# A change to a kernel

A Trainium2 kernel in raw Bass. Each change is traced through the code before it is run; then its result is given, and at the end why.

## The inputs

From the reference program:

~~~python
D_MODEL = 2048
BATCH = 1
SEQ = 256
DEPTH = 2
CHUNK = 64
N_MIXERS = 2
Q_BLOCK = 128
MLA_HEADS = 16
QK_NOPE = 128
QK_ROPE = 64
V_HEAD = 128
Q_LORA = 512
KV_LORA = 512
ROPE_THETA = 10000.0
MLA_QK = QK_NOPE + QK_ROPE
MLA_WIDTH = MLA_HEADS * V_HEAD
MLA_IN = Q_LORA + KV_LORA + QK_ROPE + MLA_WIDTH
ML_HEADS = 8
ML_QK = 128
ML_V = 256
ML_QK_WIDTH = ML_HEADS * ML_QK
ML_WIDTH = ML_HEADS * ML_V
CONV_W = 4
ML_IN = 2 * ML_QK_WIDTH + 2 * ML_WIDTH + 2 * ML_HEADS + ML_WIDTH
ALPHA = (2 * DEPTH) ** 0.25
BETA = (8 * DEPTH) ** -0.25
EPS = 1e-6
N_A_LAYERS = DEPTH // 2
N_B_LAYERS = DEPTH - N_A_LAYERS
HG_KDIM = 128
HG_HEADS = D_MODEL // HG_KDIM
HG_VDIM = D_MODEL // HG_HEADS
HG_FDIM = HG_HEADS * HG_KDIM
HG_BLOCK = CHUNK // 4
FOX_HDIM = 128
FOX_HEADS = D_MODEL // FOX_HDIM
FORGET_BIAS_INIT = 2.0
_drawn_inputs = setup_inputs
def setup_inputs(seed=0):
    out = dict(first_inputs(seed))
    for name, value in second_inputs(seed + 1).items():
        if name != "x":
            out[name + "_2"] = value
    return out
def setup_inputs(seed=0):
    import zlib
    import numpy as np
    out = dict(_drawn_inputs(seed))
    spreads = {}
    factors = {'mla_q_norm': 8.0,
     'mla_kv_norm': 8.0,
     'ml_conv_b': 3.538,
     'ml_head_norm': 8.0,
     'a_out_norm_w_2': 4.509,
     'kv_norm_w_2': 4.888,
     'kv_f_bias_2': 2.694,
     'k_norm_w_2': 8.0,
     'b_norm_w_2': 4.725,
     'b_q_norm_w_2': 8.0,
     'b_out_norm_w_2': 6.076}
    for name, (base, spread) in spreads.items():
        noise = np.random.default_rng([zlib.crc32(name.encode()), seed]).standard_normal(out[name].shape)
        drawn = base * np.exp(spread * noise) if base else spread * noise
        out[name] = __import__('jax').numpy.asarray(drawn.astype(out[name].dtype))
    for name, factor in factors.items():
        out[name] = (out[name] * factor).astype(out[name].dtype)
    return out
~~~

## The kernel

This version passes the check below. Parts that the changes do not touch are left out, as marked.

~~~python
from contextlib import ExitStack
import numpy as np
import concourse.bass as bass
from concourse import mybir
F32 = mybir.dt.float32
F32R = mybir.dt.float32r
I32 = mybir.dt.int32
U8 = mybir.dt.uint8
ALU = mybir.AluOpType
ACT = mybir.ActivationFunctionType
AX = mybir.AxisListType.X
P = 128
T = 256
TB = T // P
D = 2048
# ... lines 16 to 33 left out
class Own:
    def __init__(self, eng, sem):
        self.eng, self.sem, self.n = eng, sem, 0
        self.it, self.per = 0, 0
    def mark(self, ins):
        ins.then_inc(self.sem, 1)
        self.n += 1
    def sync(self):
        self.eng.wait_ge(self.sem, self.n + self.it * self.per)
    def then(self, ins):
        self.mark(ins)
        self.sync()
    def enter(self, it, per):
        self.it, self.per, self.start = it, per, self.n
# ... lines 48 to 51 left out
        self.it, self.per = 0, 0
def build(nc, a, out):
    with ExitStack() as ctx:
        sb = lambda name, shape, dt=F32: ctx.enter_context(nc.sbuf_tensor(name, shape, dt))
        sem = lambda name: ctx.enter_context(nc.semaphore(name))
        x_res = sb("x_res", [P, TB, D])
# ... lines 58 to 60 left out
        TA = (sb("ta_hi", [P, KT, T], F32R), sb("ta_lo", [P, KT, T], F32R))
        TBf = (sb("tb_hi", [P, KT, T], F32R), sb("tb_lo", [P, KT, T], F32R))
        ident = sb("ident", [P, P])
        ones = sb("ones", [P, T])
        colA = sb("colA", [P, NA_ROWS])
        colB = sb("colB", [P, NB_ROWS])
        colC = sb("colC", [P, NC_ROWS])
        tmpT = sb("tmpT", [P, 2, COLS])
        bstat = sb("bstat", [P, TB, 4, 6])
        mv = sb("mv", [P, TB, 2])
        nrm = sb("nrm", [P, TB, 4])
        sm = sb("sm", [P, 64])
# ... lines 73 to 79 stand in the diff
        arena = sb("arena", [P, ARENA])
        acc = ctx.enter_context(nc.psum_tensor("acc", [P, 2, TB, COLS], F32))
        ps = ctx.enter_context(nc.psum_tensor("ps", [P, 4, COLS], F32))
        ps2 = lambda b: ps[:, b:b + 2, :].rearrange("p a n -> p (a n)")
# ... lines 84 to 101 left out
        out_b1 = sem("out_b1")
# ... lines 103 to 106 left out
        pool_own, act_own, dve_own = sem("pool_own"), sem("act_own"), sem("dve_own")
# ... lines 108 to 117 left out
        nrm_a, nrm_v, xn_ok = sem("nrm_a"), sem("nrm_v"), sem("xn_ok")
# ... lines 119 to 124 left out
        def first(it):
            return isinstance(it, int) and it == 0
# ... lines 127 to 146 left out
        UNIT, TILE = {}, {}
# ... lines 148 to 182 left out
        PHD = {p[0]: p for p in PH}
        def high(act, name, p, it=0):
# ... lines 185 to 191 left out
        def low(dve, name, p, it=0):
# ... lines 193 to 198 left out
        def products(pe, name, p, src, it=0, blocks=(0, 1), ahead=lambda k: None):
            tiles = PHD[name][1]
            k, q = places(tiles)[p]
            w, kt, nu, n, tt = tiles[k][4], tiles[k][1], units(tiles), UNIT[name] + p, TILE[name] + k
# ... lines 203 to 206 left out
            if w <= NARROW:
                for j in range(KT):
                    ahead(j)
                    o = acc[0:w, tt % 2, 0, 0:T]
                    hi, lo, kk = src(k, j)
# ... lines 212 to 217 left out
            for j in range(KU):
                for b in blocks:
                    o = acc[:, tt % 2, b, 0:w]
                    hi, lo, kk = src(k, q + j)
                    xh, xl = hi[:, kk, b * P:(b + 1) * P], lo[:, kk, b * P:(b + 1) * P]
                    wh, wl = whi[:, n % SPLIT, j, 0:w], wlo[:, n % SPLIT, j, 0:w]
                    first, end = q + j == 0, q + j == kt - 1
# ... lines 225 to 243 left out
        def tile_done(eng, name, k, it=0):
            tiles = PHD[name][1]
            eng.wait_ge(w_used, UNIT[name] + ends(name)[k] + 1 + units(tiles) * it)
        def result(name, k, b, rows):
            w, bank = PHD[name][1][k][4], (TILE[name] + k) % 2
            return acc[0:rows, bank, 0, b * P:(b + 1) * P] if w <= NARROW else acc[:, bank, b, 0:w]
        def evac_act(act, name, k, dst, it=0):
            tile_done(act, name, k, it)
            nc.scalar.activation(dst, result(name, k, 0, dst.shape[0]), ACT.Copy).then_inc(out_b0, 1)
        def evac_dve(dve, name, k, dst, it=0):
# ... lines 254 to 256 left out
            nc.vector.tensor_copy(dst, result(name, k, 1, dst.shape[0])).then_inc(out_b1, 1)
        def landed(eng, name, k, it=0):
            n = TILE[name] + k + 1
            eng.wait_ge(out_b0, n + len(PHD[name][1]) * it)
            eng.wait_ge(out_b1, n + len(PHD[name][1]) * it)
# ... lines 262 to 268 left out
        def step(eng, split, evac, name, p, it=0, prev=None):
# ... lines 270 to 272 left out
            for k, e in enumerate(ends(name)):
                if p == (FIRST_L2 if name == "l2" and k == 0 and first(it) else e + LAG):
                    evac(name, k, it)
        def finish(evac, name, it=0):
            for p, k in sorted(carried(name).items()):
                evac(name, k, it)
# ... lines 279 to 290 stand in the diff
            c = cnt.n
            if weighted:
                act.wait_ge(tr_tmp, cnt.w + 1)
                src = tmpT[:, cnt.w % 2, :].rearrange("p (k t) -> p k t", t=P)
                cnt.w += 1
            else:
                act.wait_ge(tr_pe, c + 1)
                src = ps[:, c % 4, :].rearrange("p (k t) -> p k t", t=P)
            nc.scalar.activation(dst, src, ACT.Copy).then_inc(tr_hi, 1)
            cnt.n += 1
        def turn_dve(dve, cnt, dst_hi, dst_lo, col=None):
            c = cnt.n
            bank = ps[:, c % 4, :].rearrange("p (k t) -> p k t", t=P)
            if col is not None:
                dve.wait_ge(tr_pe, c + 1)
                src = tmpT[:, cnt.w % 2, :].rearrange("p (k t) -> p k t", t=P)
# ... lines 307 to 309 left out
            else:
                src = bank
            dve.wait_ge(tr_hi, c + 1)
            nc.vector.tensor_tensor(dst_lo, src, dst_hi.bitcast(F32), ALU.subtract).then_inc(tr_lo, 1)
# ... lines 314 to 349 left out
        def ln_lo(dve, cnt, b, q):
            dve.wait_ge(tr_hi, cnt.n + 1)
            nc.vector.tensor_tensor(ta_bank(1, b, q), ln_turned(q),
                                    ta_bank(0, b, q).bitcast(F32), ALU.subtract).then_inc(tr_lo, 1)
            cnt.n += 1
        A = Carve()
        lat = A(2 * TB * LORA)
        cq = lat.rearrange("p (b n) -> p b n", b=TB)
        ez, og0 = [v.rearrange("p (b n) -> p b n", b=TB) for v in (lat[:, 0:1024], lat[:, 1024:2048])]
        krT, cos, sin = A(T), A(TB, 32), A(TB, 32)
        qw1 = A(TB * 2 * QH)
# ... lines 361 to 363 left out
        qw = [A(TB, 2 * QH), qw1.rearrange("p (b n) -> p b n", b=TB)]
        kvw = [A(TB, 512) for _ in range(2)]
# ... lines 366 to 372 stand in the diff
        A = Carve()
        A.at = 4 * D
        hn = A(TB, D)
        lnw, lnb = arena[:, 0:D], arena[:, D:2 * D]
        def sems(layer, names):
            return {n: sem(f"l{layer}_{n}") for n in names.split()}
        l0 = sems(0,
# ... lines 380 to 385 stand in the diff
            def scores(self, pe, g, hh):
                c, w = 4 * g + hh, hh % 2
# ... lines 388 to 395 left out
            def mask_max(self, dve, own, g, hh):
# ... lines 397 to 401 left out
                nc.vector.scalar_tensor_tensor(s, ps[:, w, 0:384], self.scale, self.mask[:], ALU.mult,
                                               ALU.add).then_inc(self.l["msk"], 1)
# ... lines 404 to 472 left out
        def DST(name, k, b, it, eng):
            return [dst_l0, dst_l1, dst_l2, dst_l3][int(name[1])](name, k, b, it)
# ... lines 475 to 498 left out
        def spread(n, nu, first=0):
# ... lines 500 to 506 left out
        A = Carve()
        ow, zw1 = A(TB, 4 * MV), A(TB, COLS)
        arg = A(2, 384)
        A.at = 2 * D
# ... lines 511 to 544 left out
        def free_l1(eng, name, k, it):
# ... lines 546 to 550 left out
            if k < 2:
                if s > 0:
                    eng.wait_ge(l1["og"], 8 * s)
# ... lines 554 to 566 left out
            return min(at + LAG, 63)
        def out1_src(k, q):
            return TBf[0], TBf[1], q
# ... lines 570 to 581 stand in the diff
            if k < 2:
                if not first(it):
                    eng.wait_ge(l2["tf"], it)
            elif k == 2:
                if not first(it):
                    eng.wait_ge(l2["pv"], it)
            else:
                if not first(it):
                    eng.wait_ge(l2["ogp"], TB * it)
        L2_AT = {"turn": 16, "decay": 18, "diag": 21, "level": [23, 25, 27, 29, 31, 33, 35, 37], "gate": 38, "pv": 39,
                 "norm": 39, "back": 42}
        L2_OWN, L3_OWN = 4, 4
        def group(first, g, n=4):
# ... lines 595 to 599 left out
        A = Carve()
# ... lines 601 to 647 left out
        def _(sp):
            for b in range(TB):
                sp.dma_start(x_res[:, b, :], a["x"][0, b * P:(b + 1) * P, :]).then_inc(x_in[b], 16)
            def load(name, p, it=0):
                tiles = PHD[name][1]
                k, q = places(tiles)[p]
                view, kt, c0, step, w = tiles[k]
# ... lines 655 to 675 left out
        def _(pool):
            own = Own(pool, pool_own)
            own.then(nc.gpsimd.memset(ident[:], 0.0))
            nc.gpsimd.affine_select(out=ident[:], in_=ident[:], compare_op=ALU.not_equal, fill=1.0, base=0,
                                    pattern=[[-1, P]], channel_multiplier=1).then_inc(ident_ok, 1)
# ... lines 681 to 691 left out
            for i, k in enumerate(("a_norm_w_2", "a_out_norm_w_2", "kv_norm_w_2", "b_norm_w_2", "b_out_norm_w_2")):
                v = a[k] if len(a[k].shape) == 2 else a[k].rearrange("(o n) -> o n", o=1)
                pool.dma_start(stage_rows[16 * i:16 * i + 16, 1, :],
                               v.rearrange("o (k p) -> (o k) p", p=P)).then_inc(par_in, 16)
            pool.dma_start(stage_rows[80:81, 1, :], a["k_norm_w_2"].rearrange("(o n) -> o n", o=1)).then_inc(par_in, 16)
            pool.dma_start(stage_rows[81:82, 1, :], a["b_q_norm_w_2"]).then_inc(par_in, 16)
            pool.dma_start(stage_rows[0:32, 2, :], a["ln_w"].rearrange("l (k p) -> (l k) p", p=P)).then_inc(par_in, 16)
            pool.dma_start(stage_rows[32:64, 2, :], a["ln_b"].rearrange("l (k p) -> (l k) p", p=P)).then_inc(par_in, 16)
            with nc.allow_non_contiguous_dma(reason="256 positions"):
                pool.dma_start(posi[:], a["positions"].rearrange("o (b p) -> p (o b)", p=P)).then_inc(bias_in, 16)
            with nc.allow_non_contiguous_dma(reason="two columns of 16"):
# ... lines 703 to 710 stand in the diff
                f = float(np.float32(THETA) ** (-np.float32(2 * i) / np.float32(ROPE)))
                own.mark(nc.gpsimd.memset(invf[:, i:i + 1], f))
# ... lines 713 to 726 stand in the diff
            own.mark(nc.gpsimd.memset(cin[:, :, 0:PAD], 0.0))
            own.mark(nc.gpsimd.memset(mask[:], 0.0))
            own.mark(nc.gpsimd.memset(vw[:, :, :, MV:VW], 1.0))
            own.sync()
            for part in (slice(0, P), slice(T, 384)):
                nc.gpsimd.affine_select(out=mask[:, part], in_=mask[:, part], compare_op=ALU.is_ge, fill=NEG, base=0,
                                        pattern=[[-1, P]], channel_multiplier=1).then_inc(l1["pads"], 1)
            for c in range(H1):
                pool.wait_ge(l1["ex"], c + 1)
                for part in (slice(0, P), slice(T, 384)):
# ... lines 737 to 742 stand in the diff
            turn = Turn()
            def turn_x(dst, weighted, b):
                for q in range(4):
# ... lines 746 to 751 left out
            def rstd(v, lnv, r):
                own.then(nc.scalar.activation(lnv, v, ACT.Ln))
                return nc.scalar.activation(r, lnv, ACT.Exp, scale=-0.5)
            def evac(name, k, it=0):
# ... lines 756 to 758 left out
                if name in SCALED:
                    tile_done(act, name, k, it)
                    act.wait_ge(nrm_a, SCALED[name])
                    nc.scalar.activation(DST(name, k, 0, it, act), result(name, k, 0, P), ACT.Copy,
                                         scale=nrm[:, 0, 2:3]).then_inc(out_b0, 1)
# ... lines 764 to 800 left out
            def l0_side(s, p, at):
# ... lines 802 to 818 left out
                def back():
# ... lines 820 to 862 left out
            def ln_change(n, name):
                c = turn.n
                affine = lambda b, q: ln_affine_act(act, own, n, c + 4 * b + q, q)
                hi = lambda b, q: ln_hi(act, own, turn, b, q)
# ... lines 867 to 895 left out
            def gates_c():
                act.wait_ge(l1["g_pe2"], 1)
                act.wait_ge(l1["g_col"], 1)
                nc.scalar.activation(emcol, ps[:, 3, 16:32].rearrange("p (b h) -> p b h", b=TB), ACT.Exp,
                                     scale=-1.0).then_inc(l1["g_col"], 1)
# ... lines 901 to 989 left out
            def stream_scale(b):
                act.wait_ge(tr_src, 2 + b + 1)
                own.then(nc.scalar.activation(hn[:, b, :], x_res[:, b, :], ACT.Square, accum_out=nrm[:, b, 3:4]))
                own.then(nc.scalar.activation(nrm[:, b, 1:2], nrm[:, b, 3:4], ACT.Ln, scale=1.0 / D, bias=eps_col))
                nc.scalar.activation(nrm[:, b, 2:3], nrm[:, b, 1:2], ACT.Exp, scale=-0.5).then_inc(nrm_a, 1)
# ... lines 995 to 1001 stand in the diff
                    nc.scalar.activation(dT[:, 0, :], dT[:, 0, :], ACT.Ln, bias=1.0).then_inc(l2["lf"], 1)
                def gate():
                    landed(act, "l2", 3, g)
                    act.wait_ge(l2["lv"], 8 + 8 * g)
                    e = qx.rearrange("p a n -> p (a n)")
                    nc.scalar.activation(e, gw2.rearrange("p b n -> p (b n)"), ACT.Exp, scale=-1.0).then_inc(l2["ge"], 1)
                    act.wait_ge(l2["ge"], 1 + 3 * g)
                    nc.scalar.activation(e, e, ACT.Ln, bias=1.0).then_inc(l2["ge"], 1)
# ... lines 1010 to 1017 stand in the diff
                def decays(j):
                    if j > 7:
                        return
                    h = P >> j
                    act.wait_ge(l2["df"], j + 1 + 8 * g)
# ... lines 1023 to 1029 stand in the diff
                        nc.scalar.activation(dT[:, 0, b * COLS:(b + 1) * COLS], ps[:, b, :],
                                             ACT.Square).then_inc(l2["sq"], 1)
                    act.wait_ge(l2["v"], 1 + g)
                    nc.scalar.activation(sm[:, 40:48], sm[:, 32:40], ACT.Ln).then_inc(l2["rs"], 1)
                    act.wait_ge(l2["rs"], 1 + 2 * g)
                    nc.scalar.activation(sm[:, 48:56], sm[:, 40:48], ACT.Exp, scale=-0.5).then_inc(l2["rs"], 1)
                def back():
                    for b in range(TB):
                        act.wait_ge(l2["tmp"], b + 1 + TB * g)
                        nc.scalar.activation(heads_of(TBf[0], g, b), tmpT[:, b, :].rearrange("p (k t) -> p k t", t=P),
                                             ACT.Copy).then_inc(l2["hi"], 1)
# ... lines 1041 to 1090 left out
            def kv_side(g, p):
# ... lines 1092 to 1095 left out
                def keys():
                    act.wait_ge(l3["kt"], g + 1)
                    act.wait_ge(l3["f_ok"], 2)
                    nc.scalar.activation(kT3[:, group(0, g), :].rearrange("p h t -> p (h t)"), ps2(0), ACT.Copy,
                                         scale=colB[:, 80:81]).then_inc(l3["kT"], 1)
# ... lines 1101 to 1118 left out
            def q_side(g, u):
# ... lines 1120 to 1124 left out
                def turned():
                    act.wait_ge(l3["qt"], g + 1)
                    nc.scalar.activation(qT3.rearrange("p h t -> p (h t)"), ps2(0), ACT.Copy,
                                         scale=sm[:, 56:57]).then_inc(l3["qT"], 1)
# ... lines 1129 to 1144 left out
                def back():
# ... lines 1146 to 1187 left out
        def _(dve):
# ... lines 1189 to 1231 left out
            def last_residual(name, b):
# ... lines 1233 to 1237 left out
                nc.vector.scalar_tensor_tensor(x_res[:, b, 3 * COLS:], x_res[:, b, 3 * COLS:],
                                               ALPHA if RES[name] < 2 else 1.0, acc[:, n % 2, b, :],
                                               ALU.mult, ALU.add).then_inc((out_b0, out_b1)[b], 1)
            def last_stats(name, b):
                dve.wait_ge((out_b0, out_b1)[b], TILE[name] + 4)
                nc.vector.bn_stats(bstat[:, b, 3, :], x_res[:, b, 3 * COLS:]).then_inc(x_done, 1)
            def residual(name, k):
                al = ALPHA if RES[name] < 2 else 1.0
                c = slice(k * COLS, (k + 1) * COLS)
                for b, done in enumerate((out_b0, out_b1)):
# ... lines 1248 to 1251 left out
                    nc.vector.scalar_tensor_tensor(x_res[:, b, c], x_res[:, b, c], al,
                                                   acc[:, (TILE[name] + k) % 2, b, :],
                                                   ALU.mult, ALU.add).then_inc(done, 1)
                    if RES[name] < 3 and k == 3:
                        dve.wait_ge(done, TILE[name] + k + 1)
                        nc.vector.bn_stats(bstat[:, b, k, :], x_res[:, b, c]).then_inc(x_done, 1)
                if RES[name] < 3 and k < 3:
                    for b, done in enumerate((out_b0, out_b1)):
                        dve.wait_ge(done, TILE[name] + k + 1)
                        nc.vector.bn_stats(bstat[:, b, k, :], x_res[:, b, c]).then_inc(x_done, 1)
            def evac(name, k, it=0):
# ... lines 1263 to 1268 stand in the diff
                    nc.vector.tensor_scalar(DST(name, k, 1, it, dve), result(name, k, 1, P), nrm[:, 1, 2:3], None,
                                            ALU.mult).then_inc(out_b1, 1)
                    return
                evac_dve(dve, name, k, DST(name, k, 1, it, dve), it)
            def statistics(n):
                dve.wait_ge(x_done, 8 * (n + 1))
                for b in range(TB):
                    own.mark(nc.vector.bn_aggr(mv[:, b, :], bstat[:, b, :, :].rearrange("p k s -> p (k s)")))
# ... lines 1277 to 1283 left out
            def ln_scale(n, b, q0, q1):
                c = quarter(q0, q1)
                dve.wait_ge(nrm_a, 2 * n + b + 1)
                nc.vector.tensor_scalar(x_res[:, b, c], x_res[:, b, c], mv[:, b, 0:1], nrm[:, b, 2:3],
                                        ALU.subtract, ALU.mult).then_inc(xn_ok, 1)
            def ln_stream(n, i):
                pieces = [(b, q) for b in range(TB) for q in range(4)]
                half = len(pieces) // 2
                if i == 0:
                    dve.wait_ge(lnp_in, 32 * (n + 1))
                    dve.wait_ge(xn_ok, 4 * n + 4)
# ... lines 1295 to 1337 left out
            def l0_side(s, p, at):
# ... lines 1339 to 1362 left out
                def back():
# ... lines 1364 to 1407 left out
            def ln_change(n, done, name):
                c = turn.n
                affine = lambda b, q: ln_affine_dve(dve, turn, n, c + 4 * b + q, q)
                lo = lambda b, q: ln_lo(dve, turn, b, q)
# ... lines 1412 to 1579 left out
                    l1_side(s, p)
            for p in range(length("l1_out")):
                step(dve, low, evac, "l1_out", p, 0, ("l1_1", 0))
# ... lines 1583 to 1589 stand in the diff
                    own.then(nc.vector.tensor_scalar(dT[:, 0, :], f, -1.0, None, ALU.mult))
                    nc.vector.tensor_tensor(dT[:, 0, :], dT[:, 0, :], f, ALU.min).then_inc(l2["nf"], 1)
                    own.mark(nc.vector.tensor_scalar(dT[:, 1, :], f, 0.0, None, ALU.min))
                def decay():
                    f = ps2(2)
                    own.sync()
# ... lines 1596 to 1606 stand in the diff
                    nc.vector.tensor_tensor(gw, gw, e, ALU.mult).then_inc(l2["gs"], 1)
                def distance(j):
                    if j > 7:
                        return
# ... lines 1611 to 1635 stand in the diff
                    dve.wait_ge(l2["dg"], 1 + g)
                    nc.vector.tensor_tensor(aT, ps2(0).rearrange("p (n t) -> p n t", t=P),
                                            ident[:].unsqueeze(1).to_broadcast([P, 8,
                                                                                P]), ALU.mult).then_inc(l2["at"], 1)
                    scale(0)
                def level(j):
                    h = P >> j
                    scale(j + 1)
                    dve.wait_ge(l2["lv"], j + 1 + 8 * g)
                    if j == 0:
                        nc.vector.tensor_copy(a01.rearrange("p h t -> p (h t)"), ps[:, 2, :]).then_inc(l2["sel"], 1)
                    else:
# ... lines 1648 to 1659 stand in the diff
                    nc.vector.tensor_reduce(sm[:, 32:40], dT[:, 0, :].rearrange("p (n d) -> p n d", d=HD), AX,
                                            ALU.add).then_inc(l2["ss"], 1)
                    dve.wait_ge(l2["ss"], 1 + g)
                    nc.vector.tensor_scalar(sm[:, 32:40], sm[:, 32:40], 1.0 / HD, EPS, ALU.mult,
                                            ALU.add).then_inc(l2["v"], 1)
                    dve.wait_ge(l2["rs"], 2 + 2 * g)
                    for b in range(TB):
                        nc.vector.tensor_tensor(dT[:, 1, b * COLS:(b + 1) * COLS].rearrange("p (h d) -> p h d", d=HD),
                                                ps[:, b, :].rearrange("p (h d) -> p h d", d=HD),
                                                sm[:, 48 + 4 * b:52 + 4 * b].unsqueeze(2).to_broadcast([P, 4, HD]),
                                                ALU.mult).then_inc(l2["on"], 1)
                    dve.wait_ge(l2["on"], 2 + 2 * g)
                    dve.wait_ge(l2["gs"], 1 + g)
                    gw = gw2.rearrange("p b n -> p (b n)")
                    nc.vector.tensor_tensor(gw, gw, dT[:, 1, :], ALU.mult).then_inc(l2["og"], 1)
                def back():
                    for b in range(TB):
                        t = tmpT[:, b, :].rearrange("p (k t) -> p k t", t=P)
                        dve.wait_ge(l2["ogp"], b + 1 + TB * g)
                        nc.vector.tensor_tensor(t, ps[:, 2 + b, :].rearrange("p (k t) -> p k t", t=P),
                                                colB[:,
                                                     group(16,
                                                           g)].unsqueeze(2).to_broadcast([P, 4,
                                                                                          P]), ALU.mult).then_inc(l2["tmp"], 1)
# ... lines 1684 to 1795 left out
            def q_side(g, u):
# ... lines 1797 to 1806 left out
                    nc.vector.tensor_tensor(gw3[:, b, :], gw3[:, b, :], tmpT[:, 0, :], ALU.mult).then_inc(l3["gs"], 1)
                def post():
# ... lines 1809 to 1811 left out
                    flat = lambda v: v.rearrange("p b n -> p (b n)")
                    nc.vector.tensor_tensor(flat(o3), flat(gw3), flat(o3), ALU.mult).then_inc(l3["og"], 1)
                def back():
# ... lines 1815 to 1863 left out
                step(dve, low, evac, "l3_out", p, 0, ("l3_q", 3))
                q_side(3, p + length("l3_q"))
            finish(evac, "l3_out")
# ... lines 1867 to 1874 stand in the diff
                for q in range(4):
                    turn_block(x_res, b, q)
# ... lines 1877 to 1880 left out
            for p in range(SPLIT, length("l0_in")):
                products(pe, "l0_in", p, in_src)
                if p == 8:
                    pe.wait_ge(par_in, 16 * 14)
                    nc.tensor.transpose(ps[:, 0, T:T + NC_ROWS], stage_rows[0:NC_ROWS, 2, :],
                                        ident[0:NC_ROWS, 0:NC_ROWS])
                    nc.tensor.transpose(ps[:, 0, 0:NA_ROWS], stage_rows[0:NA_ROWS, 0, :], ident[0:NA_ROWS, 0:NA_ROWS])
                    nc.tensor.transpose(ps[:, 0, P:P + NB_ROWS], stage_rows[0:NB_ROWS, 1, :],
                                        ident[0:NB_ROWS, 0:NB_ROWS]).then_inc(col_pe, 1)
# ... lines 1890 to 1908 left out
            def l0_side(s, p, at):
# ... lines 1910 to 1935 left out
                def back():
# ... lines 1937 to 1976 left out
            for p in range(length("l0_out") - SPLIT):
# ... lines 1978 to 1980 left out
                    pe.wait_ge(tr_lo, 20)
                products(pe, "l0_out", p, out0_src)
# ... lines 1983 to 1989 stand in the diff
                new = lambda b, p: products(pe, name, p, in_src, 0, (b,))
                for i in range(SPLIT):
# ... lines 1992 to 2106 left out
            def l2_side(g, u):
                def turned():
                    landed(pe, "l2", 1, g)
# ... lines 2110 to 2141 stand in the diff
                    landed(pe, "l2", 2, g)
# ... lines 2143 to 2158 stand in the diff
                if u == L2_AT["diag"]:
                    diag()
# ... lines 2161 to 2163 left out
                if u == L2_AT["pv"]:
                    values()
                if u == L2_AT["back"]:
                    back()
            for p in range(SPLIT, length("l2")):
# ... lines 2169 to 2174 stand in the diff
                    products(pe, "l2", p, in_src, it)
                    l2_side(it - 1, p + length("l2"))
                    l2_side(it, p)
            for p in range(length("l2_out") - SPLIT):
                if p == 0:
                    pe.wait_ge(l2["lo"], 6)
                if p == 12:
                    pe.wait_ge(l2["lo"], 8)
# ... lines 2183 to 2231 left out
            def q_side(g, u):
# ... lines 2233 to 2243 left out
                def back():
# ... lines 2245 to 2307 left out
~~~

## The check

Each version is built for the chip and then run in the instruction-level simulator with its race detector on. The run must end, and the outputs must be finite and agree with the reference within bounds. A version can fail by a data race, a semaphore race, a deadlock, NaN or inf, wrong values, a read of memory that it has not written, or a refusal by the build. The simulator fills memory that was never written with NaN and refuses most reads of bytes that still belong to an earlier tile. The race detector takes semaphore waits and drains, with what follows from them, as order. Queue order serves between TensorE's matmuls and transposes, except in the row-tile case below; on another engine it does not order a compute instruction's write after an earlier compute instruction's read, whatever the distance. It also counts as data races, when nothing orders them, two engines on one PSUM bank and 32-partition quadrant, reads included; two matmuls from different row tiles of one tiling mode into one bank and quadrant; and two Pool instructions in which different Q7 cores both read or both write the same 16 partitions, the cores being counted from each operand's start partition. A wait on an engine's compute instruction covers its earlier compute instructions. Most reads of SBUF or PSUM bytes last written under another tensor's name are refused, padding included.

## Change 1, to the kernel above

~~~diff
--- before.py
+++ after.py
@@ -73,7 +73,6 @@
         eps_col = sm[:, 58:59]
         mask = sb("mask", [P, 384])
         posi = sb("posi", [P, TB], I32)
-        lvl = sb("lvl", [P, 7, 64], U8)
         gbias = sb("gbias", [16, 2])
         pick = sb("pick", [P, 16], F32R)
         ARENA = 14016
@@ -279,12 +278,15 @@
         class Turn:
             def __init__(self):
                 self.n, self.w = 0, 0
-        def turn_pe(pe, cnt, srcs):
+        def reverse(v):
+            return v[:, ::-1]
+        def turn_pe(pe, cnt, srcs, backwards=False):
             c = cnt.n
             if c >= 4:
                 pe.wait_ge(tr_lo, c - 3)
             for j, s in enumerate(srcs):
-                m = nc.tensor.transpose(ps[:, c % 4, j * P:(j + 1) * P], s, ident[:])
+                o = ps[:, c % 4, j * P:(j + 1) * P]
+                m = nc.tensor.transpose(reverse(o) if backwards else o, s, ident[:])
             m.then_inc(tr_pe, 1)
             cnt.n += 1
         def turn_act(act, cnt, dst, weighted):
@@ -366,7 +368,7 @@
         zw = [A(TB, 512) for _ in range(4)]
         early = Carve()
         early.at = A.at - 2048
-        stage_rows, posf, invf, lvf, angle = early(3, P), early(4), early(32), early(7, 64), early(6, TB * 32)
+        stage_rows, posf, invf, angle = early(3, P), early(4), early(32), early(6, TB * 32)
         qr, rt = A(TB, 2, ROPE), A(4, TB * 2 * 32)
         qT0, kT0, qrT0 = A(2, T), A(2, T), A(2, T)
         sS, sPT = A(2, 384), A(2, 384)
@@ -380,6 +382,8 @@
                   "kr_in lat_sq lat_v lat_r lat_ok kr_ok kr_pe kr_T z_e z_ok rope tr trA trV sc msk mx ex pt ptc pv o")
         SMALL = 24
         FIRST_L2 = 15
+        FLIP_L2 = 13
+        scale_back = nrm[:, 1, 0:1]
         class Heads:
             def __init__(self, l, scale, mask, qk, v, S, PT):
                 self.l, self.scale, self.mask, self.qk, self.v, self.S, self.PT = l, scale, mask, qk, v, S, PT
@@ -570,12 +574,26 @@
         A = Carve()
         qw2, fw2, vw2, gw2 = [A(TB, COLS) for _ in range(4)]
         G4 = 4 * T
-        qT2, kT2, bT2 = A(4, T), A(4, T), A(4, T)
+        qT2, kT2 = A(8, P), A(8, P)
+        SUM = P + 2
+        bT2 = A(8, SUM)
         aT = A(8, P)
         a01 = A(4, P)
         dT = A(2, G4)
-        qx = A(2, 2 * T)
-        l2 = sems(2, "tq tf qT nf lf kx kt ge gs dg at df ee op lv sel pv sq ss v rs on og ogp tmp hi lo")
+        qx, kx = A(2, 2 * T), A(2, 2 * T)
+        lvl = A(7 * P).bitcast(U8).rearrange("p (i t) -> p i t", t=4 * P)
+        lvf, flip = A(P), A(P)
+        def flat(v):
+            return v.rearrange("p n t -> p (n t)")
+        def packed(v, h):
+            return v.rearrange("p (n b r) -> p b n r", b=2, r=h)
+        def halves(v, h, first, step):
+            return bass.AP(v.tensor, v.offset + first, [list(v.ap[0]), [step, 2], [2 * h, T // h], [1, h]])
+        def key_half(v, h):
+            return halves(v, h, 0, 2 * T + h)
+        def query_half(v, h):
+            return halves(v, h, h, 2 * T - h)
+        l2 = sems(2, "tq tf qT nf lf kx kt ge gs dg at df ee op lv sel pv sq ss v rs on og ogp tmp hi lo back rev masks")
         def dst_l2(name, k, b, it):
             return (qw2, fw2, vw2, gw2)[k][:, b, :]
         def free_l2(eng, name, k, it):
@@ -703,8 +721,7 @@
                 pool.dma_start(gbias[:, 0:1], a["ml_gate_b"].rearrange("o n -> n o")).then_inc(bias_in, 16)
                 pool.dma_start(gbias[:, 1:2], a["kv_f_bias_2"].rearrange("(n o) -> n o", o=1)).then_inc(bias_in, 16)
             own.mark(nc.gpsimd.memset(ones[:], 1.0))
-            own.mark(nc.gpsimd.memset(mask[:], 0.0))
-            own.then(nc.gpsimd.memset(lvf, 1.0))
+            own.then(nc.gpsimd.memset(mask[:], 0.0))
             own.then(nc.gpsimd.memset(qrT0[ROPE:, 0, :], 0.0))
             own.then(nc.gpsimd.memset(qrT0[0:ROPE, 1, :], 0.0))
             for i in range(32):
@@ -713,14 +730,6 @@
             own.sync()
             for part in (slice(0, P), slice(T, 384)):
                 own.mark(nc.gpsimd.memset(mask[0:64, part.start + 64:part.stop], NEG))
-            for i in range(7):
-                h = 64 >> i
-                v = lvf[:, i, :].rearrange("p (n r) -> p n r", r=h)
-                own.then(nc.gpsimd.affine_select(out=v, in_=v, compare_op=ALU.is_ge, fill=0.0, base=0,
-                                                 pattern=[[-2 * h, 64 // h], [0, h]], channel_multiplier=1))
-                own.then(nc.gpsimd.affine_select(out=v, in_=v, compare_op=ALU.is_ge, fill=0.0, base=h - 1,
-                                                 pattern=[[2 * h, 64 // h], [0, h]], channel_multiplier=-1))
-                own.mark(nc.gpsimd.tensor_copy(lvl[:, i, :], lvf[:, i, :]))
             own.sync()
             nc.gpsimd.memset(posf[:, 2:3], 0.0).then_inc(const_ok, 1)
             pool.wait_ge(xn_ok, 1)
@@ -737,6 +746,21 @@
                     v = arg[:, c % 2, part]
                     nc.gpsimd.affine_select(out=v, in_=v, compare_op=ALU.is_ge, fill=0.0, base=0,
                                             pattern=[[1, P]], channel_multiplier=-1).then_inc(l1["sel"], 1)
+            pool.wait_ge(xn_ok, 5)
+            own.then(nc.gpsimd.memset(flip, 0.0))
+            nc.gpsimd.affine_select(out=flip, in_=flip, compare_op=ALU.not_equal, fill=1.0, base=1 - P,
+                                    pattern=[[1, P]], channel_multiplier=1).then_inc(l2["masks"], 1)
+            for i in range(7):
+                h = 64 >> i
+                own.then(nc.gpsimd.memset(lvf, 1.0))
+                v = lvf.rearrange("p (n r) -> p n r", r=h)
+                own.then(nc.gpsimd.affine_select(out=v, in_=v, compare_op=ALU.is_ge, fill=0.0, base=0,
+                                                 pattern=[[-h, P // h], [0, h]], channel_multiplier=1))
+                own.then(nc.gpsimd.affine_select(out=v, in_=v, compare_op=ALU.is_ge, fill=0.0, base=h - 1,
+                                                 pattern=[[h, P // h], [0, h]], channel_multiplier=-1))
+                nc.gpsimd.tensor_copy(lvl[:, i, :].rearrange("p (m t) -> p m t", t=P),
+                                      lvf.unsqueeze(1).to_broadcast([P, 4, P])).then_inc(l2["masks"], 1)
+                pool.wait_ge(l2["masks"], i + 2)
         @block.scalar
         def _(act):
             own = Own(act, act_own)
@@ -995,7 +1019,7 @@
             def l2_side(g, u):
                 def turned():
                     act.wait_ge(l2["tq"], 1 + g)
-                    nc.scalar.activation(qT2.rearrange("p h t -> p (h t)"), ps2(0), ACT.Copy).then_inc(l2["qT"], 1)
+                    nc.scalar.activation(flat(qT2), ps2(0), ACT.Copy).then_inc(l2["qT"], 1)
                     act.wait_ge(l2["nf"], 1 + g)
                     nc.scalar.activation(dT[:, 0, :], dT[:, 0, :], ACT.Exp).then_inc(l2["lf"], 1)
                     act.wait_ge(l2["lf"], 1 + 2 * g)
@@ -1010,8 +1034,8 @@
                     act.wait_ge(l2["ge"], 2 + 3 * g)
                     nc.scalar.activation(e, e, ACT.Exp, scale=-1.0).then_inc(l2["ge"], 1)
                 def keys():
-                    act.wait_ge(l2["kx"], 4 + 4 * g)
-                    nc.scalar.activation(kT2.rearrange("p h t -> p (h t)"), dT[:, 0, :], ACT.Exp).then_inc(l2["kt"], 1)
+                    act.wait_ge(l2["kx"], 9 + 9 * g)
+                    nc.scalar.activation(flat(kT2), dT[:, 0, :], ACT.Exp).then_inc(l2["kt"], 1)
                 def diag():
                     decays(0)
                     decays(1)
@@ -1023,7 +1047,7 @@
                     d = dT[:, j % 2, :].rearrange("p (n c r) -> p n c r", c=2, r=h)
                     for c in (0, 1):
                         nc.scalar.activation(d[:, :, c, :], d[:, :, c, :], ACT.Exp,
-                                             scale=(-1.0, 1.0)[c]).then_inc(l2["ee"], 1)
+                                             scale=1.0 if c and j else -1.0).then_inc(l2["ee"], 1)
                 def norm():
                     act.wait_ge(l2["pv"], 1 + g)
                     for b in range(TB):
@@ -1263,6 +1287,15 @@
                 if name in RES:
                     return residual(name, k)
                 FREE(dve, name, k, it)
+                if name == "l2":
+                    if k == 0 and first(it):
+                        dve.wait_ge(l2["back"], 1)
+                        nc.vector.tensor_copy(scale_back, ps[:, 0, 0:1]).then_inc(l2["rev"], 1)
+                    tile_done(dve, name, k, it)
+                    dve.wait_ge(l2["rev"], 1)
+                    nc.vector.tensor_scalar(DST(name, k, 1, it, dve), result(name, k, 1, P), scale_back, None,
+                                            ALU.mult).then_inc(out_b1, 1)
+                    return
                 if name in SCALED:
                     tile_done(dve, name, k, it)
                     dve.wait_ge(nrm_a, SCALED[name])
@@ -1583,7 +1616,6 @@
                 l1_rest(1, p)
             ln_change(1, "l1_out", "l2")
             def l2_side(g, u):
-                flat = lambda v: v.rearrange("p h t -> p (h t)")
                 def turned():
                     f = ps2(2)
                     dve.wait_ge(l2["tf"], 1 + g)
@@ -1596,11 +1628,12 @@
                     dve.wait_ge(l2["lf"], 2 + 2 * g)
                     own.then(nc.vector.tensor_tensor(flat(kT2), dT[:, 1, :], dT[:, 0, :], ALU.subtract))
                     own.mark(nc.vector.tensor_tensor(dT[:, 0, :], flat(kT2), f, ALU.subtract))
-                    for h in range(4):
-                        nc.vector.tensor_tensor_scan(bT2[:, h, :], ones[:], kT2[:, h, :], 0.0, ALU.mult,
-                                                     ALU.add).then_inc(l2["kx"], 1)
+                    nc.vector.memset(bT2[:, 4:8, 0:1], 0.0).then_inc(l2["kx"], 1)
+                    for n in range(8):
+                        nc.vector.tensor_tensor_scan(bT2[:, n, n // 4:n // 4 + P], ones[:, 0:P], kT2[:, n, :], 0.0,
+                                                     ALU.mult, ALU.add).then_inc(l2["kx"], 1)
                     own.sync()
-                    dve.wait_ge(l2["kx"], 4 + 4 * g)
+                    dve.wait_ge(l2["kx"], 9 + 9 * g)
                 def gate():
                     dve.wait_ge(l2["ge"], 3 + 3 * g)
                     e, gw = qx.rearrange("p a n -> p (a n)"), gw2.rearrange("p b n -> p (b n)")
@@ -1611,25 +1644,33 @@
                     h = P >> j
                     if j < 2:
                         dve.wait_ge(l2["kt"], 1 + g)
-                    else:
-                        dve.wait_ge(l2["lv"], j - 1 + 8 * g)
-                    b = flat(bT2).rearrange("p (n r) -> p n r", r=2 * h)
-                    nc.vector.tensor_tensor(dT[:, j % 2, :].rearrange("p (n r) -> p n r", r=2 * h), b,
-                                            b[:, :, h - 1:h].to_broadcast([P, G4 // (2 * h), 2 * h]),
+                    if j == 0:
+                        at = [[4 * SUM + 1, 2], [SUM, 4], [0, P]]
+                        nc.vector.tensor_tensor(dT[:, 0, :].rearrange("p (b m t) -> p b m t", b=2, t=P),
+                                                bT2.rearrange("p (b m) s -> p b m s", b=2)[:, :, :, 0:P],
+                                                bass.AP(bT2.tensor, bT2.offset + P - 1, [list(bT2.ap[0])] + at),
+                                                ALU.subtract).then_inc(l2["df"], 1)
+                        return
+                    d = dT[:, j % 2, :].rearrange("p (m n r) -> p m n r", m=8, r=2 * h)
+                    b = bT2[:, :, 0:P].rearrange("p m (n r) -> p m n r", r=2 * h)
+                    nc.vector.tensor_tensor(d, b, b[:, :, :, h:h + 1].to_broadcast([P, 8, 64 // h, 2 * h]),
                                             ALU.subtract).then_inc(l2["df"], 1)
                 def scale(j):
                     if j > 7:
                         return
-                    h = P >> j
+                    h, d = P >> j, dT[:, j % 2, :]
                     dve.wait_ge(l2["ee"], 2 * j + 2 + 16 * g)
                     if j == 0:
                         dve.wait_ge(l2["qT"], 1 + g)
-                    half = lambda v, c: v.rearrange("p (n c r) -> p n c r", c=2, r=h)[:, :, c, :]
-                    nc.vector.tensor_tensor(half(dT[:, j % 2, :], 0), half(dT[:, j % 2, :], 0), half(flat(kT2), 0),
+                        nc.vector.tensor_tensor(kx[:, 0, :], d[:, 0:2 * T], flat(kT2)[:, 0:2 * T],
+                                                ALU.mult).then_inc(l2["op"], 1)
+                        nc.vector.tensor_tensor(qx[:, 0, :], d[:, 2 * T:], flat(qT2)[:, 2 * T:],
+                                                ALU.mult).then_inc(l2["op"], 1)
+                        return
+                    nc.vector.tensor_tensor(packed(kx[:, j % 2, :], h), key_half(d, h), key_half(flat(kT2), h),
                                             ALU.mult).then_inc(l2["op"], 1)
-                    nc.vector.tensor_tensor(qx[:, j % 2, :].rearrange("p (n r) -> p n r", r=h),
-                                            half(dT[:, j % 2, :], 1),
-                                            half(flat(qT2), 1), ALU.mult).then_inc(l2["op"], 1)
+                    nc.vector.tensor_tensor(packed(qx[:, j % 2, :], h), query_half(d, h), query_half(flat(qT2), h),
+                                            ALU.mult).then_inc(l2["op"], 1)
                 def diag():
                     distance(0)
                     distance(1)
@@ -1648,12 +1689,9 @@
                         dve.wait_ge(l2["at"], 1 + g)
                         dve.wait_ge(l2["sel"], j + 8 * g)
                         nc.vector.memset(sm[:, 57:58], 0.0)
-                        o = aT.rearrange("p n (m c r) -> p n m c r", c=2, r=h)[:, :, :, 1, :]
-                        m = lvl[:, j - 1, :].rearrange("p (m r) -> p m r",
-                                                       r=h).unsqueeze(1).to_broadcast([P, 8, 64 // h, h])
-                        nc.vector.copy_predicated(o, m,
-                                                  ps[:, 2 + j % 2, :].rearrange("p (n m r) -> p n m r", n=8,
-                                                                                r=h)).then_inc(l2["sel"], 1)
+                        dve.wait_ge(l2["masks"], 8)
+                        nc.vector.copy_predicated(query_half(flat(aT), h), packed(lvl[:, j - 1, :], h),
+                                                  packed(ps[:, 2 + j % 2, :], h)).then_inc(l2["sel"], 1)
                     distance(j + 2)
                 def norm():
                     dve.wait_ge(l2["sq"], 2 + 2 * g)
@@ -1867,8 +1905,8 @@
         @block.tensor
         def _(pe):
             turn = Turn()
-            def turn_block(src, b, q):
-                turn_pe(pe, turn, [src[:, b, (4 * q + j) * P:(4 * q + j + 1) * P] for j in range(4)])
+            def turn_block(src, b, q, backwards=False):
+                turn_pe(pe, turn, [src[:, b, (4 * q + j) * P:(4 * q + j + 1) * P] for j in range(4)], backwards)
             pe.wait_ge(ident_ok, 1)
             for b in range(TB):
                 pe.wait_ge(x_in[b], 16)
@@ -1983,7 +2021,7 @@
                 l0_side(3, p, l0_at("l0_out"))
             def ln_turn(n, b, q):
                 pe.wait_ge(xn_ok, 4 * n + 2 * b + (1 if q == 0 else 2))
-                turn_block(x_res, b, q)
+                turn_block(x_res, b, q, n == 1 and b == 1)
             def ln_change(n, done, src, name):
                 at = turn.n
                 last = lambda b, i: products(pe, done, length(done) - SPLIT + i, src, 0, (b,))
@@ -2110,32 +2148,25 @@
                     for w, bank in ((qw2, 0), (fw2, 2)):
                         for h in range(4):
                             for b in range(TB):
-                                m = nc.tensor.transpose(ps2(bank)[:, h * T + b * P:h * T + (b + 1) * P],
-                                                        w[:, b, h * P:(h + 1) * P], ident[:])
+                                n = 4 * b + h
+                                m = nc.tensor.transpose(ps2(bank)[:, n * P:(n + 1) * P], w[:, b, h * P:(h + 1) * P],
+                                                        ident[:])
                         m.then_inc(l2["tq" if bank == 0 else "tf"], 1)
                 def diag():
                     pe.wait_ge(l2["qT"], 1 + g)
                     pe.wait_ge(l2["kt"], 1 + g)
-                    for h in range(4):
-                        for b in range(TB):
-                            c = slice(b * P, (b + 1) * P)
-                            m = nc.tensor.matmul(ps2(0)[:, (2 * h + b) * P:(2 * h + b + 1) * P], kT2[:, h, c],
-                                                 qT2[:, h, c], start=True, stop=True)
+                    for n in range(8):
+                        m = nc.tensor.matmul(ps2(0)[:, n * P:(n + 1) * P], kT2[:, n, :], qT2[:, n, :], start=True,
+                                             stop=True)
                     m.then_inc(l2["dg"], 1)
                 def level(j):
                     pe.wait_ge(l2["op"], 2 * j + 2 + 16 * g)
                     if j >= 2:
                         pe.wait_ge(l2["sel"], j - 1 + 8 * g)
-                    k = dT[:, j % 2, :].rearrange("p (h t) -> p h t", t=T)
                     for h in range(4):
-                        if j == 0:
-                            m = nc.tensor.matmul(ps[:, 2, h * P:(h + 1) * P], k[:, h, 0:P],
-                                                 qx[:, 0, h * P:(h + 1) * P], start=True, stop=True)
-                            continue
-                        for b in range(TB):
-                            n = 2 * h + b
-                            m = nc.tensor.matmul(ps[:, 2 + j % 2, n * 64:(n + 1) * 64], k[:, h, b * P:(b + 1) * P],
-                                                 qx[:, j % 2, n * 64:(n + 1) * 64], start=True, stop=True)
+                        o = slice(h * P, (h + 1) * P)
+                        m = nc.tensor.matmul(ps[:, 2 + j % 2, o], kx[:, j % 2, o], qx[:, j % 2, o], start=True,
+                                             stop=True)
                     m.then_inc(l2["lv"], 1)
                 def values():
                     pe.wait_ge(l2["sel"], 8 + 8 * g)
@@ -2143,16 +2174,16 @@
                     for h in range(4):
                         v = lambda b: vw2[:, b, h * HD:(h + 1) * HD]
                         o = slice(h * HD, (h + 1) * HD)
-                        nc.tensor.matmul(ps[:, 0, o], aT[:, 2 * h, :], v(0), start=True, stop=True)
+                        nc.tensor.matmul(ps[:, 0, o], aT[:, h, :], v(0), start=True, stop=True)
                         nc.tensor.matmul(ps[:, 1, o], a01[:, h, :], v(0), start=True, stop=False)
-                        m = nc.tensor.matmul(ps[:, 1, o], aT[:, 2 * h + 1, :], v(1), start=False, stop=True)
+                        m = nc.tensor.matmul(ps[:, 1, o], aT[:, 4 + h, :], v(1), start=False, stop=True)
                     m.then_inc(l2["pv"], 1)
                 def back():
                     pe.wait_ge(l2["og"], 1 + g)
                     for b in range(TB):
                         for i in range(4):
-                            m = nc.tensor.transpose(ps[:, 2 + b, i * P:(i + 1) * P], gw2[:, b, i * P:(i + 1) * P],
-                                                    ident[:])
+                            o = ps[:, 2 + b, i * P:(i + 1) * P]
+                            m = nc.tensor.transpose(reverse(o) if b else o, gw2[:, b, i * P:(i + 1) * P], ident[:])
                         m.then_inc(l2["ogp"], 1)
                 if u == L2_AT["turn"]:
                     turned()
@@ -2169,6 +2200,11 @@
                 if p in (4, 6):
                     pe.wait_ge(tr_lo, at + 7 + (p - 4) // 2)
                 products(pe, "l2", p, in_src)
+                if p == FLIP_L2:
+                    pe.wait_ge(nrm_a, 6)
+                    pe.wait_ge(l2["masks"], 1)
+                    nc.tensor.matmul(ps[:, 0, 0:2], flip, nrm[:, 1, 2:4], start=True,
+                                     stop=True).then_inc(l2["back"], 1)
                 l2_side(0, p)
             with pe.Fori(1, 4) as it:
                 for p in range(length("l2")):
~~~

### Trace

1. Hunks in order.
- Tensor `lvl` goes.
- `reverse` is added; `turn_pe` may write its PSUM output backwards.
- `early` loses `lvf`, and `angle` moves down.
- `FLIP_L2 = 13` and `scale_back = nrm[:, 1, 0:1]` are added.
- The l2 arena is recarved: `qT2`, `kT2` as (8, P), `bT2` as (8, 130), and new `kx`, `lvl`, `lvf`, `flip`; semaphores `back`, `rev`, `masks`.
- Pool loses the early masks and builds new ones after `xn_ok` 5.
- ACT: `kx` waits of 9, and exp scale -1 at j = 0.
- DVE: evacuation of l2 block 1 by `scale_back`; scans, distance, scale and level change.
- PE: ln 1 block 1 is turned backwards, blocks are indexed 4b+h, levels are packed, there is a flip matmul at p = 13, and `back` reverses.

2. Does the arena hold it? The four inputs take 4096 elements; `qT2`, `kT2` reach 6144, `bT2` 7184, `aT` 8208, `a01` 8720, `dT` 10768, `qx` 11792, `kx` 12816, `lvl` 13712, `lvf` 13840, `flip` 13968. ARENA is 14016, so it fits. `lvl` has 896 words, which is 3584 bytes, equal to 7 × 512. SBUF outside the arena shrinks.

3. Early area. `stage_rows`, `posf` and `invf` keep their places. `angle` moves from 868..1252 to 420..804, relative to the start of `zw[2]`. The old `angle` already overlapped `zw[2]` and `zw[3]`, so the writers of these two already had to follow its readers. `mask` is now `own.then`, before its 64-partition NEG writes. Closed.

4. Does Pool overwrite live arena bytes? It writes 12816..13968 after `xn_ok` 5. Increment 5 is ln 1's first `ln_scale`, which follows `nrm_a` and, through block 0's statistics, `x_done` 15. All l1_out products but block 1's last ones, which read `TBf` and not the arena, and the l1 work feeding them all, precede it. `hn` spans 8192..12288 and `lnw`, `lnb` span 0..4096, so ACT's Square output does not touch `flip` or `lvl`. `kx` overlaps `hn`, but its first write is in l2 `scale(0)`, after ACT's `qT` and `ee` increments. Closed.

5. Pool's contents. `flip` is filled where p + i = 127, an anti-identity. The memset is waited for before the select. For i = 0, h = 64: the selects keep p-64n ≥ 0 and 63+64n-p ≥ 0, a block diagonal of 64. For i = 6, h = 1: the identity. Each copy raises `masks` to i+2 and Pool waits for it before the next memset of `lvf`. The total is 1+7 = 8, DVE's wait. Every operand starts at partition 0, so each core keeps its own partitions.

6. Flip matmul. Is bank 0 free at p = 13? PE has passed `tr_lo, at + 8` at p = 6, so all eight turns are read. `nrm_a` 6 is `stream_scale(1)`'s final increment, so columns 2 and 3 of `nrm` are written. Output column 0 is the reversed rstd. fp32 operands into PSUM are legal. DVE waits `back` 1, copies, and waits `rev` 1 before using the pointer scalar. The next PE write of bank 0 is `turned` at u = 16, behind `landed` of tile 1, which follows that copy on DVE.

7. Can this deadlock? DVE asks for `back` at p = 15, after `low` of 15. PE needs products up to 13, `nrm_a` 6 and `masks` 1, which Pool raises after `xn_ok` 5. ACT's own tile 0 evacuation at p = 15 already needs the stream scale. The call site of `stream_scale` is left out, but the flip wait comes after product 13 has been issued, and ACT reaches its evacuation without product 15. No cycle appears in printed lines. In later trips `first(it)` is false and `rev` stays at 1.

8. Does `scale_back` survive? `stream_scale` writes only columns 1 to 3. The statistics writer is left out, but ln 2 follows the last l2 evacuation.

9. Is reversed time consistent? TA block 1 has reversed columns, so output rows of q, f, v and gate in block 1 are all reversed. DVE scales them by the reversed rstd; ACT keeps block 0 with `nrm[:, 0, 2:3]`. In `back` the transpose with `b` = 1 reverses again, so l2_out sees forward time. The negative step is on a PSUM fp32 output with 4-byte-aligned elements; the pairwise write the Trainium skill describes in "PSUM — Partial Sum Buffer" concerns 1- or 2-byte transposes.

10. Scans. Block 0 holds inclusive sums at 0..127. Block 1 has 0 at column 0, by memset, and sums at 1..128. The first 128 columns are thus exclusive suffix sums S. Columns 128 and 129 of block 0 and 129 of block 1 are never read. `kx` gains 1+8 = 9 per trip, and both waits say 9+9g. ACT overwrites `kT2` only after 9.

11. Distance 0. The reference offset is P-1 for b = 0 and P-1+4·130+1 = 648 for b = 1, which is block 4, column 128. Exp with -1 gives the decay from key to block end, and from block start through the query. Both are at most 1. ACT's c split does not match the blocks here, yet both halves use -1, so it does not matter.

12. Distance j ≥ 1. The reference is index h. Block 0: keys exp(B_h - B_s), queries exp(B_t - B_h). Block 1: the first half are queries, exp(S_h - S_t), and the second half keys, exp(S_s - S_h). The products are exp(B_t - B_s) and exp(S_s - S_t), both right and bounded.

13. Packing, j = 1, h = 64: `key_half` starts at 0 and 512+64; `query_half` at 64 and 512. There are T//h = 4 groups, and packed n is 512/128 = 4. For j = 7, h = 1: 256 groups on both sides. Does the packed output partition equal the key's natural index? Packed position 2hn+bh+r equals 2hn+r for block 0 and 2hn+h+r for block 1, exactly the key halves. The mask of h-blocks picks matching (n, b). `aT` receives it in the right rows.

14. Level 0 gives `a01` from block 0 keys and block 1 queries. `values` uses `aT[:, h]`, and `aT[:, 4 + h]` with `v(1)`, in the same index. Each accumulation in bank 1 is finished before the next head's `start=True`.

15. The removed `lv` wait: does `distance(j)` overwrite `dT` under a reader? PE reads `kx` now. The remaining readers are `scale(j-2)`, on DVE. Queue order is not enough, but `level(j-2)` waits `lv` j-1, and PE raised that after `op` 2(j-2)+2, which covers the reads. `kx`/`qx` slot (j+1)%2 was last read by PE `level(j-1)`, covered by `lv` j. At j = 7, then j = 0 of the next trip, `lv` 8 covers it. ACT's gate uses `qx` after `lv` 8+8g.

16. Counts per trip: `op` 16, `df` 8, `ee` 16, `sel` 8, `lv` 8. All match the waits. PE reuses bank 2+j%2 after `sel` j-1. Successive `copy_predicated` wait for `sel` j. DVE patterns have at most three free dimensions, and only one input comes from PSUM.

17. Weighing: the riskiest new access is the `dT` rewrite without its old wait, closed by `dve.wait_ge(l2["lv"], j + 1 + 8 * g)` in `level`. What remains open is how the builder takes `v[:, ::-1]` and the U8 `bitcast`; no printed line shows a refusal. The forecast is a pass.

Verdict before the run: it passes the check (chance of passing: 79 in 100).

### Result

The version passed the check. It also gave the right result on a Trainium2 chip.

## Why change 1 passed

A near version failed with a data race:

~~~text
RaceCondition: Serialization hazard (Pool instruction with Q7 core 4 writing SBUF partitions 64-79 then Pool instruction with Q7 core 0 writing SBUF partitions 64-79): the earlier instruction is Pool instruction #27 and engine Pool is only synchronized with Pool instructions through #5 when the current instruction issues; two Q7 cores both reading, or both writing, the same 16 SBUF partitions at the same time can corrupt data and hang the Pool engine (seen on trn2 hardware). Make the Pool engine wait for the earlier instruction's completion before it issues the current one.
Earlier instruction:
[cut]
~~~

From that version to this one:

~~~diff
--- before.py
+++ after.py
@@ -722,5 +722,5 @@
                 pool.dma_start(gbias[:, 1:2], a["kv_f_bias_2"].rearrange("(n o) -> n o", o=1)).then_inc(bias_in, 16)
             own.mark(nc.gpsimd.memset(ones[:], 1.0))
-            own.mark(nc.gpsimd.memset(mask[:], 0.0))
+            own.then(nc.gpsimd.memset(mask[:], 0.0))
             own.then(nc.gpsimd.memset(qrT0[ROPE:, 0, :], 0.0))
             own.then(nc.gpsimd.memset(qrT0[0:ROPE, 1, :], 0.0))
~~~

The easiest break was in Pool's setup. The removed `own.then(nc.gpsimd.memset(lvf, 1.0))` did more than fill `lvf`: its wait covered the earlier unwaited `ones` and `mask` memsets. Next comes `own.then(nc.gpsimd.memset(qrT0[ROPE:, 0, :], 0.0))`, whose operand starts at partition 64. Cores are counted from that start, so core 0 writes partitions 64-79. In a memset over all 128 partitions, core 4 writes them. The `then` of that `qrT0` line waits only after its own issue, too late for the pair.

The near version had `own.mark(nc.gpsimd.memset(mask[:], 0.0))` there, and its message names exactly core 4, then core 0, on partitions 64-79, with Pool synchronised only through #5. The ids are not tied to lines; the pair is likely the `mask` memset (or `ones`, equally unwaited) and the `qrT0` one. This version's `own.then(nc.gpsimd.memset(mask[:], 0.0))` makes Pool wait for both full-width memsets first. The deciding rule, two cores on the same 16 partitions without a wait, comes from the check and the message. The different bytes of `mask` and `qrT0` do not matter.

The trace in hindsight. The forecast was right. The risk that the near version shows was not closed, though: step 3 saw `mask` become `own.then` but tied it to the "64-partition NEG writes", which start at partition 0 and already follow an `own.sync()`; the pair with `qrT0[ROPE:, 0, :]` was not examined. Step 5 counted cores only for the new masks. Steps 10 to 16 recount correctly: 9 `kx` increments, offset 648, and the `dT` rewrite behind `lv` j-1. Steps 7 and 8 leaned on left-out lines, the `stream_scale` call site and the statistics writer, and step 6 on an unprinted value of `at`. The result settles these, and step 17's doubts over `v[:, ::-1]` and the U8 `bitcast`.

To carry over. When a change removes a Pool instruction that also carried a wait, list the unwaited Pool instructions before it and compare their core-to-partition map with the next operand's, counting cores from each start partition.
